# A change to a kernel

A Trainium2 kernel in Tile. Each change is traced through the code before it is run; then its result is given, and at the end why.

## The inputs

From the reference program:

~~~python
D_MODEL = 1024
BATCH = 1
SEQ = 512
DEPTH = 2
HEAD_DIM = 64
ATTN_SCALE = HEAD_DIM ** -0.5
ROPE_THETA = 10000.0
Q_BLOCK = 128
NEG_INF = -1e30
NORM_EPS = 1e-6
A_HEADS = D_MODEL // (4 * HEAD_DIM)
A_KV_HEADS = max(1, A_HEADS // 2)
A_WINDOW = 128
B_HEADS = D_MODEL // (4 * HEAD_DIM)
B_KV_HEADS = 1
CMP_STRIDE = 16
CMP_LEN = 2 * CMP_STRIDE
CMP_HIDDEN = 4 * HEAD_DIM
SLC_LEN = 64
SLC_TOPK = 16
NSA_WINDOW = 512
SLC_FORCED_SCORE = 1e9
C_HEAD_DIM = 128
C_HEADS = D_MODEL // (2 * C_HEAD_DIM)
CONV_WIDTH = 4
GDN_CHUNK = 64
D_FF_RAW = -(-8 * D_MODEL // 3)
D_FF = -(-D_FF_RAW // 256) * 256
A_Q = A_HEADS * HEAD_DIM
A_KV = A_KV_HEADS * HEAD_DIM
B_Q = B_HEADS * HEAD_DIM
B_KV = B_KV_HEADS * HEAD_DIM
B_GATES = 3 * B_HEADS
C_QK = C_HEADS * C_HEAD_DIM
MIX_WIDTH = A_Q + B_Q + C_QK
IN_SPLITS = (A_Q, A_KV, A_KV, B_Q, B_KV, B_KV, B_KV, B_KV, B_KV, B_KV, B_GATES, 3 * C_QK, C_QK, C_HEADS, C_HEADS)
IN_WIDTH = sum(IN_SPLITS)
_drawn_inputs = setup_inputs
def setup_inputs(seed: int = 0) -> dict:
    key = jax.random.key(seed)
    ks = jax.random.split(key, 24)
    f32 = jnp.float32
    L, D = DEPTH, D_MODEL
    cmp_in = CMP_LEN * HEAD_DIM
    def nrm(k, shape, scale):
        return jax.random.normal(k, shape, f32) * scale
    dt = jnp.exp(jax.random.uniform(ks[16], (L, C_HEADS), f32, math.log(1e-3), math.log(1e-1)))
    return {
        'x': nrm(ks[0], (BATCH, SEQ, D), 1.0),
        'c': nrm(ks[1], (BATCH, D), 1.0),
        'norm_mix': 1.0 + nrm(ks[2], (L, D), 0.1),
        'norm_ffn': 1.0 + nrm(ks[3], (L, D), 0.1),
        'ada_w': nrm(ks[4], (L, D, 6 * D), 0.5 * D ** -0.5),
        'ada_b': nrm(ks[5], (L, 6 * D), 0.01),
        'w_in': nrm(ks[6], (L, D, IN_WIDTH), D ** -0.5),
        'attn_sinks': nrm(ks[7], (L, A_HEADS), 1.0),
        'cmp_k_w1': nrm(ks[8], (L, cmp_in, CMP_HIDDEN), cmp_in ** -0.5),
        'cmp_k_w2': nrm(ks[9], (L, CMP_HIDDEN, HEAD_DIM), CMP_HIDDEN ** -0.5),
        'cmp_v_w1': nrm(ks[10], (L, cmp_in, CMP_HIDDEN), cmp_in ** -0.5),
        'cmp_v_w2': nrm(ks[11], (L, CMP_HIDDEN, HEAD_DIM), CMP_HIDDEN ** -0.5),
        'cmp_pe_k': nrm(ks[12], (L, CMP_LEN, HEAD_DIM), 0.1),
        'cmp_pe_v': nrm(ks[13], (L, CMP_LEN, HEAD_DIM), 0.1),
        'gdn_conv_w': nrm(ks[14], (L, CONV_WIDTH, 3 * C_QK), CONV_WIDTH ** -0.5),
        'gdn_A_log': jnp.log(jax.random.uniform(ks[15], (L, C_HEADS), f32, 1.0, 16.0)),
        'gdn_dt_bias': dt + jnp.log(-jnp.expm1(-dt)),
        'gdn_norm': 1.0 + nrm(ks[17], (L, C_HEAD_DIM), 0.1),
        'w_out': nrm(ks[18], (L, MIX_WIDTH, D), MIX_WIDTH ** -0.5),
        'w_gate_up': nrm(ks[19], (L, D, 2 * D_FF), D ** -0.5),
        'w_down': nrm(ks[20], (L, D_FF, D), D_FF ** -0.5),
        'final_norm': 1.0 + nrm(ks[21], (D,), 0.1),
    }
def setup_inputs(seed=0):
    import zlib
    import numpy as np
    out = dict(_drawn_inputs(seed))
    spreads = {}
    factors = {'ada_b': 3.952,
     'attn_sinks': 33.305,
     'cmp_k_w1': 5.295,
     'cmp_k_w2': 5.023,
     'cmp_pe_k': 8.0,
     'cmp_pe_v': 8.0,
     'gdn_A_log': 3.808,
     'gdn_norm': 3.222}
    for name, (base, spread) in spreads.items():
        noise = np.random.default_rng([zlib.crc32(name.encode()), seed]).standard_normal(out[name].shape)
        drawn = base * np.exp(spread * noise) if base else spread * noise
        out[name] = jnp.asarray(drawn.astype(out[name].dtype))
    for name, factor in factors.items():
        out[name] = (out[name] * factor).astype(out[name].dtype)
    return out
~~~

## The kernel

This version passes the check below. Parts that the changes do not touch are left out, as marked.

~~~python
from contextlib import ExitStack
import numpy as np
import concourse.bass as bass
import concourse.tile as tile
from concourse import mybir
F32 = mybir.dt.float32
F32R = mybir.dt.float32r
AF = mybir.ActivationFunctionType
OP = mybir.AluOpType
AX = mybir.AxisListType
PSUM = bass.MemoryType.PSUM
D = 1024
S = 512
DEPTH = 2
NK = 8
NB = 4
NH = 4
HD = 64
CD = 128
D_FF = 2816
NF = D_FF // 128
NCMP = 31
CMPW = 32
EPS = 1e-6
NEG = -1e30
SCALE = HD ** -0.5
AQ, AK, AV, BQ, BKC, BKS, BVS, BKW, BVW, CQKV, CZ, CAB = (
    0, 256, 384, 512, 768, 896, 960, 1024, 1088, 1164, 2700, 3212)
_CONST = {}
def _consts():
# ... lines 31 to 61 left out
    at, cols = {}, 0
    for name, a in parts.items():
        at[name] = (cols, a.shape[1])
        cols += a.shape[1]
    return np.ascontiguousarray(np.concatenate(list(parts.values()), axis=1)), at
CONSTS, CONST_AT = _consts()
def trunk(ctx, tc, I, out, dbg=None):
    nc = tc.nc
    V, A, G, T = nc.vector, nc.scalar, nc.gpsimd, nc.tensor
    dbg = dbg or {}
    cp = ctx.enter_context(tc.tile_pool(name="cp", bufs=1))
    xp = ctx.enter_context(tc.tile_pool(name="xp", bufs=1))
    b8 = ctx.enter_context(tc.tile_pool(name="b8", bufs=1))
    wr = ctx.enter_context(tc.tile_pool(name="wr", bufs=2))
    wp = ctx.enter_context(tc.tile_pool(name="wp", bufs=2))
    c8 = ctx.enter_context(tc.tile_pool(name="c8", bufs=1))
    ab = ctx.enter_context(tc.tile_pool(name="ab", bufs=3))
    s2 = ctx.enter_context(tc.tile_pool(name="s2", bufs=16))
    sm = ctx.enter_context(tc.tile_pool(name="sm", bufs=1))
    ps = ctx.enter_context(tc.tile_pool(name="ps", bufs=3, space=PSUM))
    BANKS = dict(mm=2, gd=2, tp=2, po=2)
    def P(tag, name):
        return ps.tile([128, 512], F32, tag=tag, name=name, bufs=BANKS[tag])
    SLOTS = dict(u=6, g=4, vn=1, ot=1, st=1, pt=2)
    SLOT_OF = dict(ssq="st", vn="vn", ot="ot", st="st", ptt="pt", ee="pt")
    for n in ("gsq", "dt", "td", "pq", "p64", "osq", "kd"):
        SLOT_OF[n] = "g"
    def S2(name, dt=F32):
        tag = SLOT_OF.get(name, "u")
        return s2.tile([128, 512], dt, tag=tag, name=name, bufs=SLOTS[tag])
    def B8(tag, name, shape=(128, 4, 512), dt=F32):
        n = int(np.prod(shape[1:]))
        t = b8.tile([128, 2048], dt, tag=tag, name=name)
        t = t[:, :n]
        if len(shape) == 3:
            t = t.rearrange("p (a b) -> p a b", a=shape[1])
        return t
    def small(name, n, bufs=2):
        return sm.tile([128, n], F32, tag=name, name=name, bufs=bufs)
    def mm(o, l, r, start=True, stop=True):
        return T.matmul(o, l, r, start=start, stop=stop)
    def view4(t):
        return t.rearrange("p (a b) -> p a b", a=4)
    cst = cp.tile([128, CONST_AT["eye16"][0]], F32, name="cst")
    def const(name):
        a, n = CONST_AT[name]
        return cst[:, a:a + n]
    ident = const("ident")
    nv = 113 + 8
    vrow = [S2(f"vrow{l}") for l in range(DEPTH)]
    vcol = [cp.tile([128, nv], F32, name=f"vcol{l}") for l in range(DEPTH)]
    mods = [cp.tile([128, 48], F32, name=f"mods{l}") for l in range(DEPTH)]
    na = [cp.tile([128, 8], F32, name=f"na{i}") for i in range(2 * DEPTH)]
    hsc = cp.tile([128, DEPTH, 12], F32, name="hsc")
    mhalf = cp.tile([128, 16], F32, name="mhalf")
    onesd = cp.tile([128, 2], F32, name="onesd")
    scol = cp.tile([128, 8], F32, name="scol")
    cst_ = [cp.tile([128, 128], F32, name=f"cs{j}") for j in range(2)]
    xws = [cp.tile([128, 2, 4, 32], F32, name=f"xw{j}") for j in range(2)]
    kc = cp.tile([128, 64], F32, name="kc")
    vcb = cp.tile([128, 2, 128], F32, name="vcb")
    for t in cst_ + xws + [kc, vcb]:
        G.memset(t, 0.0)
    def rows(ap, n):
        return ap.rearrange("(r c) -> r c", c=128)[:n]
    nc.sync.dma_start(cst[:, 0:128], I["consts"][:, 0:128])
    nc.sync.dma_start(vrow[0][113:121, :128], rows(I["c"][0], 8))
    def load_vrows(l):
        v = vrow[l]
        nc.sync.dma_start(v[0:8, :128], rows(I["norm_mix"][l], 8))
        nc.sync.dma_start(v[8:16, :128], rows(I["norm_ffn"][l], 8))
        nc.sync.dma_start(v[16:64, :128], rows(I["ada_b"][l], 48))
        nc.sync.dma_start(v[64:112, :128], I["gdn_conv_w"][l].rearrange("w (r c) -> (w r) c", c=128))
        nc.sync.dma_start(v[112:113, :128], rows(I["gdn_norm"][l], 1))
    load_vrows(0)
    xin = [B8(f"q{2 + j}", f"xin{j}", (128, 2, 1024)) for j in range(2)]
    for j in range(2):
        nc.sync.dma_start(xin[j], I["x"][0, 256 * j:256 * j + 256].rearrange("(b p) c -> p b c", p=128))
    V.memset(mhalf, -0.5)
    V.memset(onesd, 1.0 / D)
    def turn_vrows(l, n):
        p = P("tp", "pv")
        T.transpose(p[:, :n], vrow[l][0:n, :128], ident[0:n, 0:n])
        V.tensor_copy(vcol[l][:, :n], p[:, :n])
    turn_vrows(0, 121)
    A.activation(scol, vcol[0][:, 113:121], AF.Silu)
    def ada_raw():
        return wr.tile([128, 4, 512], F32, tag="wraw", name="araw")
    def ada_raw2():
        return ab.tile([128, 2, 512], F32, tag="ab", name="araw2")
    def ada(l, m, halves=(0, 1), tile_=ada_raw, eng=G):
        for half in halves:
            c0 = m * D + half * 512
            c = m * 8 + half * 4
            k = 0
            acc = None
            while k < NK:
                raw = tile_()
                nk = raw.shape[1]
                nc.sync.dma_start(raw, I["ada_w"][l, k * 128:(k + nk) * 128, c0:c0 + 512]
                                  .rearrange("(k p) c -> p k c", p=128))
                for kk in range(nk):
                    t = raw[:, kk]
                    if tile_ is ada_raw:
                        if k == 0:
                            acc = S2("acc")
                        o = acc
                    else:
                        o = t
                    if eng is V and k:
                        V.scalar_tensor_tensor(o, t, scol[:, k:k + 1], acc, op0=OP.mult, op1=OP.add)
                    elif eng is V:
                        V.tensor_scalar(o, t, scol[:, 0:1], None, op0=OP.mult)
                    elif k:
                        A.activation(t, t, AF.Copy, scale=scol[:, k:k + 1])
                        G.tensor_tensor(o, t, acc, op=OP.add)
                    else:
                        A.activation(o, t, AF.Copy, scale=scol[:, 0:1])
                    acc = o
                    k += 1
                yield
            p = P("tp", "pada")
            for j in range(4):
                T.transpose(p[:, j * 128:j * 128 + 128], acc[:, j * 128:j * 128 + 128], ident)
            V.tensor_reduce(mods[l][:, c:c + 4], view4(p), axis=AX.X, op=OP.add)
            V.tensor_add(mods[l][:, c:c + 4], mods[l][:, c:c + 4], vcol[l][:, 16 + c:20 + c])
            if m in (1, 4):
                i = 2 * l + (m == 4)
                g = (0 if m == 1 else 8) + half * 4
                V.scalar_tensor_tensor(na[i][:, half * 4:half * 4 + 4], mods[l][:, c:c + 4], 1.0, vcol[l][:, g:g + 4],
                                       op0=OP.add, op1=OP.mult)
    def run(g):
        for _ in g:
            pass
    HALF = (slice(0, 256), slice(256, 512))
    class Norm:
        def __init__(self, a, b, tags):
            self.a, self.b, self.tags = a, b, tags
            self.pre, self.ssq = None, S2("ssq")
        def add(self, k, sl=slice(0, 512), eng=V):
            if k == 0:
                A.activation(self.ssq[:, sl], xt[k][:, sl], AF.Square)
                return
            sq = S2("sq")
            A.activation(sq[:, sl], xt[k][:, sl], AF.Square)
            eng.tensor_tensor(self.ssq[:, sl], self.ssq[:, sl], sq[:, sl], op=OP.add)
        def stat(self, i):
            p = P("tp", "pstat")
            for b in range(2):
                mm(p[:, b:b + 1], self.ssq[:, i * 256 + b * 128:i * 256 + b * 128 + 128], onesd[:, 0:1])
            ms = small("ms", 2)
            V.tensor_scalar(ms, p[:, 0:2], EPS, None, op0=OP.add)
            rs = small("rs", 2)
            G.tensor_tensor(rs, ms, mhalf[:, 0:2], op=OP.pow)
            pb = P("po", "pbc")[:, 0:256]
            for b in range(2):
                mm(pb[:, b * 128:b * 128 + 128], rs[:, b:b + 1].to_broadcast([128, 128]), ident)
            return pb
# ... lines 220 to 236 left out
        def parts(self):
            return tuple([self.h[2 * (k // 4) + n][:, k % 4] for k in range(NK)] for n in (0, 1))
    MIX, FFN = ("h0", "h1", "q2", "q3"), ("h0", "h1", "h2", "h3")
    class Last:
        def add(self, k, sl, eng):
            pass
    def norm_mix(l):
        return Norm(na[2 * l], mods[l][:, 0:8], MIX)
    def norm_ffn(l):
        return Norm(na[2 * l + 1], mods[l][:, 24:32], FFN)
    xt = [xp.tile([128, 512], F32, name=f"x{k}") for k in range(NK)]
# ... lines 248 to 252 left out
    first = iter([(b8, t) for t in ("h0", "h1", "q0", "q1")] + [(c8, t) for t in ("ck", "cq", "cv", "cz")])
    def first_raw():
        pool, tag = next(first)
        return pool.tile([128, 4, 512], F32, tag=tag, name="araw")
    def vt_weights(l):
# ... lines 258 to 260 left out
        for k0, nk in ((0, 3), (3, 3), (6, 2)):
            raw = ab.tile([128, 1024], F32, tag="ab", name="rawt")[:, :nk * 276].rearrange("p (k c) -> p k c", k=nk)
# ... lines 263 to 285 left out
    def raw_piece(w, r0, nk, c0, n):
        raw = wr.tile([128, 2048], F32, tag="wraw", name="wraw")
        v = raw[:, :nk * n].rearrange("p (k c) -> p k c", k=nk)
        nc.sync.dma_start(v, w[r0:r0 + 128 * nk, c0:c0 + n].rearrange("(k p) c -> p k c", p=128))
        return v
    def split(src, to=None):
        nk, n = src.shape[1], src.shape[2]
        if to is not None:
            hi, lo = to
        else:
            hi, lo = (wp.tile([128, 1024], F32R, tag=t, name=t)[:, :nk * n].rearrange("p (k c) -> p k c", k=nk)
                      for t in ("whi", "wlo"))
        A.activation(hi, src, AF.Copy)
        V.tensor_tensor(lo, src, hi.bitcast(F32), op=OP.subtract)
        return hi, lo
    def product(p, w, r, c0=0, sl=slice(0, 512)):
        (wh, wl), (rh, rl) = w, r
        n = len(rh)
        for k in range(n):
            a, b = wh[:, k, c0:c0 + 128], wl[:, k, c0:c0 + 128]
            mm(p[:, sl], a, rh[k][:, sl], start=(k == 0), stop=False)
            mm(p[:, sl], a, rl[k][:, sl], start=False, stop=False)
            mm(p[:, sl], b, rh[k][:, sl], start=False, stop=(k == n - 1))
    def update(m, p, g, norm_, sl=slice(0, 512)):
        V.scalar_tensor_tensor(xt[m][:, sl], p[:, sl], g, xt[m][:, sl], op0=OP.mult, op1=OP.add)
        if norm_ is not None:
            norm_.add(m, sl, G if m < NK - 1 else V)
    def late():
        nc.sync.dma_start(cst[:, 128:], I["consts"][:, 128:CONST_AT["eye16"][0]])
        for l in range(DEPTH):
            for n, name in enumerate(("attn_sinks", "gdn_A_log", "gdn_dt_bias")):
                src = I[name]
                nc.sync.dma_start(hsc[:, l, 4 * n:4 * n + 4], bass.AP(
                    tensor=src.tensor, offset=src.offset + 4 * l, ap=[[0, 128], [1, 4]]))
        load_vrows(1)
        turn_vrows(1, 113)
    def halves(ms, tile_, then, n):
        for m in ms:
            tile_(0, m)
        after = then(0)
        for j, m in enumerate(ms):
            tile_(1, m)
            for _ in range(n if j else 1):
                next(after, None)
        run(after)
        run(then(1))
    def resident(i, k, n):
        t = c8.tile([128, 2, k, n], F32R, tag=("ck", "cq", "cv", "cz")[i], name="wres")
        return t[:, 0], t[:, 1]
    def layer(l, side, norm, vt):
        w_in = I["w_in"][l]
        vc, md = vcol[l], mods[l]
        def feed(n=2):
            for _ in range(n):
                next(side, None)
# ... lines 341 to 345 left out
        vtok = c8.tile([128, NB, 256], F32, tag="vtok", name="vtok")
# ... lines 347 to 364 left out
        A.activation(e, e, AF.Exp, scale=-1.0)
        z = small("spz", 16, 1)
        V.tensor_scalar(z, e, 2.0, None, op0=OP.add)
# ... lines 368 to 375 left out
        V.scalar_tensor_tensor(q, q, 1.0, z, op0=OP.add, op1=OP.mult)
        V.tensor_scalar(xa, xa, 0.0, None, op0=OP.max)
        V.scalar_tensor_tensor(xa, q, 2.0, xa, op0=OP.mult, op1=OP.add)
# ... lines 379 to 387 left out
        A.activation(eg, p[:, 0:48], AF.Exp)
        nca = small("nca", 16, 1)
        V.tensor_scalar(nca, p[:, 48:64], -1.0, None, op0=OP.mult)
        egc, esuf, eglast = eg[:, 0:16], eg[:, 16:32], eg[:, 32:48]
        ckv = {n: c8.tile([128, NH, S], F32, tag=n, name=n) for n in ("ck", "cq", "cv", "cz")}
        def conv(p, n, hd):
            ti = {"cq": 0, "ck": 4, "cv": 8}[n] + hd
            cw = [vc[:, 64 + 12 * w + ti:65 + 12 * w + ti] for w in range(4)]
            acc = S2("cacc")
            A.activation(acc, p, AF.Identity, scale=cw[3])
            for s in (1, 2, 3):
                V.scalar_tensor_tensor(acc[:, s:], p[:, :S - s], cw[3 - s], acc[:, s:], op0=OP.mult, op1=OP.add)
            if n != "cv":
                A.activation(ckv[n][:, hd], acc, AF.Silu)
                return
            A.activation(acc, acc, AF.Silu)
            p = P("gd", "pt")
            for c in range(NB):
                T.transpose(p[:, c * 128:c * 128 + 128], acc[:, c * 128:c * 128 + 128], ident)
            V.tensor_tensor(ckv[n][:, :, hd * 128:hd * 128 + 128], view4(p),
                            beta[:, :, hd:hd + 1].to_broadcast([128, 4, 128]), op=OP.mult)
        def pair(c0, then, first=None):
            raw = raw_piece(w_in, 0, NK, c0, 256) if first is None else first
            for j in range(2):
                w = split(raw[:, :, j * 128:j * 128 + 128])
                p = P("mm" if first is None else "gd", "pj")
                for sl in (slice(0, 512),) if first is None else HALF:
                    product(p, w, h, 0, sl)
                then(p, j)
                feed()
        def convs(n, off):
            for j in range(2):
                pair(CQKV + off + 256 * j, lambda p, i: conv(p, n, 2 * j + i), ck_raw if (n, j) == ("ck", 0) else None)
        convs("ck", 512)
        convs("cq", 0)
        ck, cq, cv, cz = ckv["ck"], ckv["cq"], ckv["cv"], ckv["cz"]
        ss = small("ss", 32, 1)
        def turn(src, c):
            p = P("gd", "pt")
            for hd in range(NH):
                T.transpose(p[:, hd * 128:hd * 128 + 128], src[:, hd, c * 128:c * 128 + 128], ident)
            return p
        def sumsq(p, dst, junk):
            A.activation(junk, p, AF.Square)
            V.tensor_reduce(dst, view4(junk), axis=AX.X, op=OP.add)
        for c in range(NB):
            p = turn(ck, c)
            j = S2("gsq")
            sumsq(p, ss[:, 4 * c:4 * c + 4], j)
            p = turn(cq, c)
            j = S2("gsq")
            sumsq(p, ss[:, 16 + 4 * c:20 + 4 * c], j)
        rr = small("rr", 32, 1)
        V.tensor_scalar(ss, ss, EPS, None, op0=OP.add)
        G.tensor_tensor(rr[:, 0:16], ss[:, 0:16], mhalf, op=OP.pow)
        G.tensor_tensor(rr[:, 16:32], ss[:, 16:32], mhalf, op=OP.pow)
        rk = rr[:, 0:16]
        cols = small("gcols", 80, 1)
        bneg, scn, kdc, rqs, qsc = (cols[:, 16 * n:16 * n + 16] for n in range(5))
        beta16 = small("beta16", 16, 1)
        V.tensor_copy(beta16.rearrange("p (b c) -> p b c", b=4), beta)
        V.scalar_tensor_tensor(bneg, rk, -1.0, beta16, op0=OP.mult, op1=OP.mult)
# ... lines 450 to 453 left out
        at = B8("q1", "at", (128, 16, 128))
        qk = B8("h2", "qk", (128, 16, 128))
        for c in range(NB):
# ... lines 457 to 462 left out
            V.tensor_tensor(view4(dt_), view4(p), const("mband")[:, 0:128].unsqueeze(1).to_broadcast([128, 4, 128]), op=OP.add)
            for hd in range(NH):
                i = 4 * c + hd
                d = dt_[:, hd * 128:hd * 128 + 128]
                A.activation(d, d, AF.Exp, bias=nca[:, i:i + 1])
            p = P("po", "pbr")
            for hd in range(NH):
                i = 4 * c + hd
                mm(p[:, hd * 128:hd * 128 + 128], bneg[:, i:i + 1].to_broadcast([128, 128]), ident)
            ee = S2("ee")
            V.tensor_tensor(ee, p, dt_, op=OP.mult)
            G.tensor_tensor(view4(dt_), view4(dt_), ident.unsqueeze(1).to_broadcast([128, 4, 128]), op=OP.add)
            for src, dst, f in ((ck, at, ee), (cq, qk, dt_)):
                p = P("gd", "pkk")
                for hd in range(NH):
                    mm(p[:, hd * 128:hd * 128 + 128], ck[:, hd, cs], src[:, hd, cs])
                for hd in range(NH):
                    i = 4 * c + hd
                    V.scalar_tensor_tensor(dst[:, i], p[:, hd * 128:hd * 128 + 128], rk[:, i:i + 1],
                                           f[:, hd * 128:hd * 128 + 128], op0=OP.mult, op1=OP.mult)
        convs("cv", 1024)
        for j in range(2):
            pair(CZ + 256 * j, lambda p, i, j=j: A.activation(cz[:, 2 * j + i], p, AF.Silu))
        lane = B8("q0", "lane", (128, 2048))
        al = lane[:, 0:512].rearrange("p (i j) -> p i j", i=16)
        a16 = lane[:, 512:768].rearrange("p (i j) -> p i j", i=16)
        xl = lane[:, 768:1024].rearrange("p (i c) -> p i c", i=16)
        pr = lane[:, 1024:1280].rearrange("p (i c) -> p i c", i=16)
        x2 = lane[:, 1280:1792].rearrange("p (x i c) -> p x i c", x=2, i=16)
        up = B8("h3", "up", (128, 16, 128))
        G.memset(up, 0.0)
        for r in range(4):
            s = slice(32 * r, 32 * r + 32)
            V.transpose(al[s].rearrange("p i (h m) -> p i h m", h=2), at[s, :, s].rearrange("p m (h i) -> p i h m", h=2))
        nc.sync.dma_start(lane[:, 768:1024], I["consts"][:, CONST_AT["eye16"][0]:])
# ... lines 498 to 500 left out
        for j in range(15):
            n = 15 - j
            G.tensor_tensor(pr[:, :n], a16[:, j + 1:, j:j + 1].to_broadcast([128, n, 16]),
                            xl[:, j:j + 1].to_broadcast([128, n, 16]), op=OP.mult)
            G.tensor_tensor(xl[:, j + 1:], xl[:, j + 1:], pr[:, :n], op=OP.add)
        for n, m_ in enumerate((m0, m1)):
# ... lines 507 to 525 left out
        V.tensor_tensor(td, p16, d16, op=OP.add)
# ... lines 527 to 563 left out
        och, ocl = B8("q0", "och", dt=F32R), B8("q1", "ocl", dt=F32R)
        st = None
        for c in range(NB):
            cs = slice(c * 128, c * 128 + 128)
            hs = [slice(hd * 128, hd * 128 + 128) for hd in range(NH)]
            r_ = cv[:, c]
            if c < NB - 1:
                p = turn(ck, c)
                kd = S2("kd")
                V.tensor_tensor(view4(kd), view4(p), kdc[:, 4 * c:4 * c + 4].unsqueeze(2).to_broadcast([128, 4, 128]),
                                op=OP.mult)
            if c:
                p = P("gd", "pks")
                for hd in range(NH):
                    mm(p[:, hs[hd]], ck[:, hd, cs], st[:, hs[hd]])
                for hd in range(NH):
                    i = 4 * c + hd
                    V.scalar_tensor_tensor(r_[:, hs[hd]], p[:, hs[hd]], scn[:, i:i + 1], r_[:, hs[hd]],
                                           op0=OP.mult, op1=OP.add)
            p = P("gd", "pvn")
            for hd in range(NH):
                mm(p[:, hs[hd]], up[:, 4 * c + hd], r_[:, hs[hd]])
            vn = S2("vn")
            A.activation(vn, p, AF.Copy)
            ot = S2("ot")
            if c:
                p = P("gd", "pqs")
                for hd in range(NH):
                    mm(p[:, hs[hd]], cq[:, hd, cs], st[:, hs[hd]])
                for hd in range(NH):
                    i = 4 * c + hd
                    A.activation(ot[:, hs[hd]], p[:, hs[hd]], AF.Identity, scale=qsc[:, i:i + 1])
            if c < NB - 1:
                p = P("gd", "psu")
                for hd in range(NH):
                    mm(p[:, hs[hd]], kd[:, hs[hd]], vn[:, hs[hd]])
                if c == 0:
                    st = S2("st")
                    V.tensor_copy(st, p)
                else:
                    for hd in range(NH):
                        i = 4 * c + hd
                        V.scalar_tensor_tensor(st[:, hs[hd]], st[:, hs[hd]], eglast[:, i:i + 1], p[:, hs[hd]],
                                               op0=OP.mult, op1=OP.add)
            p = P("gd", "pin")
            for hd in range(NH):
                mm(p[:, hs[hd]], qk[:, 4 * c + hd], vn[:, hs[hd]])
            for hd in range(NH):
                i = 4 * c + hd
                if c:
                    V.scalar_tensor_tensor(ot[:, hs[hd]], p[:, hs[hd]], rqs[:, i:i + 1], ot[:, hs[hd]],
                                           op0=OP.mult, op1=OP.add)
                else:
                    A.activation(ot[:, hs[hd]], p[:, hs[hd]], AF.Identity, scale=rqs[:, i:i + 1])
            j = S2("osq")
            so = small("so", 4)
            sumsq(ot, so, j)
            V.tensor_scalar(so, so, 1.0 / CD, EPS, op0=OP.mult, op1=OP.add)
            ro = small("ro", 4)
            G.tensor_tensor(ro, so, mhalf[:, 0:4], op=OP.pow)
            G.tensor_tensor(view4(ot), view4(ot), ro.unsqueeze(2).to_broadcast([128, 4, 128]), op=OP.mult)
            p = P("gd", "pot")
            for hd in range(NH):
                T.transpose(p[:, hs[hd]], ot[:, hs[hd]], ident)
            V.scalar_tensor_tensor(view4(j), view4(p), vc[:, 112:113], cz[:, :, cs], op0=OP.mult, op1=OP.mult)
            A.activation(och[:, :, cs], view4(j), AF.Copy)
            V.tensor_tensor(ocl[:, :, cs], view4(j), och[:, :, cs].bitcast(F32), op=OP.subtract)
        def rope(p, dst):
            w = S2("sw")
            for r in range(4):
                A.activation(w[32 * r:32 * r + 32], p[32 * (r ^ 1):32 * (r ^ 1) + 32], AF.Copy)
            V.tensor_tensor(dst, p, const("cos"), op=OP.mult)
            G.tensor_tensor(w, w, const("sin"), op=OP.mult)
            V.tensor_add(dst, dst, w)
        def stack_q(src, half, dst):
            a, b = (slice(0, 64), slice(64, 128)) if half == 0 else (slice(64, 128), slice(0, 64))
            A.activation(dst[a], src[a], AF.Copy)
            V.tensor_tensor(dst[b], src[a], dst[a].bitcast(F32), op=OP.subtract)
        def stack_k(src, half, hi, lo):
            a = slice(64 * half, 64 * half + 64)
            for b in (slice(0, 64), slice(64, 128)):
                A.activation(hi[b], src[a], AF.Copy)
            for b in (slice(0, 64), slice(64, 128)):
                V.tensor_tensor(lo[b], src[a], hi[a].bitcast(F32), op=OP.subtract)
        aq, bq, bqr = (ab.tile([128, 2, 512], F32, tag="ab", name=n) for n in ("aq", "bq", "bqr"))
        kvx = c8.tile([128, 2, 512], F32, tag="kvx", name="kvx")
        ksw = c8.tile([128, 512], F32, tag="ksw", name="ksw")
        akd = ab.tile([128, 2, 512], F32, tag="ab4", name="akd", bufs=1)
        def single(view, then):
            w = split(view)
            p = P("mm", "pj")
            product(p, w, h)
            then(p)
        def shifted(p):
            for j in range(2):
                src = p[64 * j:64 * j + 64]
                A.activation(kvx[0:64, j], src, AF.Copy)
                A.activation(kvx[64:128, j, 0:S - 1], src[:, 1:S], AF.Copy)
        def both(p, j):
            A.activation(bq[:, j], p, AF.Copy)
            rope(p, bqr[:, j])
        def rope_k(p):
            t = S2("kr")
            rope(p, t)
            for j in range(2):
                for b in range(2):
                    A.activation(akd[64 * b:64 * b + 64, j], t[64 * j:64 * j + 64], AF.Copy)
# ... lines 671 to 677 left out
        w2 = c8.tile([128, 2, 3, 64], F32, tag="w2", name="w2")
# ... lines 679 to 681 left out
        def squeeze(piece):
            raw = wr.tile([128, 2, 4, 256], F32, tag="wraw", name="craw")
# ... lines 684 to 697 left out
        raw2 = wr.tile([128, 2048], F32, tag="wraw", name="wraw")[:, :1024].rearrange("p (k c) -> p k c", k=8)
# ... lines 699 to 704 left out
        def rope_q(p, j):
            rope(p, aq[:, j])
            squeeze(2 + j)
# ... lines 708 to 722 left out
        for hd in range(NH):
            for j in range(2):
                mm(p[32 * hd:32 * hd + NCMP, 0:64], hct[:, j, 32:32 + NCMP], w2[:, j, 2], start=(j == 0), stop=(j == 1))
        for hd in range(NH):
# ... lines 727 to 729 left out
        def weights_t(pts, nkb):
            p, t = P("tp", "ppt"), S2("ptt")
            res = []
            for pt in pts:
                o = len(res) * nkb
                for kb in range(nkb):
                    T.transpose(p[:, (o + kb) * 128:(o + kb) * 128 + 128], pt[:, kb * 128:kb * 128 + 128], ident)
                res.append(t[:, o * 128:(o + nkb) * 128])
            n = len(pts) * nkb * 128
            A.activation(t[:, :n], p[:, :n], AF.Copy)
            return res
        def attend(score, order, qb, k0, mask, wgt, sink=None):
            n = (qb + 1 - k0) * 128
            mx, lsum = small("mx", 4, 4), small("lsum", 4, 4)
            pts = [None] * NH
            pack = 512 // n
            for i, hd in enumerate(order):
                if i % pack == 0:
                    pb, tb = P("mm", "psc"), S2("sc")
                p, t = (x[:, i % pack * n:i % pack * n + n] for x in (pb, tb))
                score(p, hd, slice(qb * 128, qb * 128 + 128), slice(k0 * 128, k0 * 128 + n))
                V.tensor_tensor_reduce(t, p, mask[:, mask.shape[1] - n:], 1.0, -3e38, OP.add, OP.max, mx[:, hd:hd + 1])
                pts[hd] = t
            nm = small("nm", 4, 4)
            if sink is not None:
                V.scalar_tensor_tensor(mx, sink, 1.0 / SCALE, mx, op0=OP.mult, op1=OP.max)
            V.tensor_scalar(nm, mx, -SCALE, None, op0=OP.mult)
            for hd in range(NH):
                A.activation(pts[hd], pts[hd], AF.Exp, bias=nm[:, hd:hd + 1], scale=SCALE,
                             accum_out=lsum[:, hd:hd + 1])
            if sink is not None:
                es = small("es", 4, 4)
                V.tensor_add(es, sink, nm)
                A.activation(es, es, AF.Exp)
                V.tensor_add(lsum, lsum, es)
            V.reciprocal(lsum, lsum)
            if wgt is not None:
                V.tensor_mul(lsum, lsum, wgt)
            for hd in range(NH):
                (V, G)[hd % 2].tensor_scalar(pts[hd], pts[hd], lsum[:, hd:hd + 1], None, op0=OP.mult)
            return pts
        def emit_o(po, j0, qb):
            v = po[:, 0:256].rearrange("p (a b) -> p a b", a=2)
            o = (slice(None), slice(j0, j0 + 2), slice(qb * 128, qb * 128 + 128))
            A.activation(abh[o], v, AF.Copy)
            V.tensor_tensor(abl[o], v, abh[o].bitcast(F32), op=OP.subtract)
        def mix_values(po, pts, nkb, val, start, stop):
            for j2 in range(2):
                two = pts[2 * j2:2 * j2 + 2]
                pt = weights_t(two, nkb) if nkb <= 2 else weights_t(two[:1], nkb) + weights_t(two[1:], nkb)
                for j in range(nkb):
                    for i in range(2):
                        mm(po[64 * i:64 * i + 64, 128 * j2:128 * j2 + 128], val(j, 2 * j2 + i),
                           pt[i][:, j * 128:j * 128 + 128],
                           start=(start and j2 == 0 and j == 0), stop=(stop and j2 == 1 and j == nkb - 1))
        bqs, bks, abh, abl = (B8(t, n, dt=F32R) for t, n in zip(MIX, ("bqs", "bks", "abh", "abl")))
        sink = hsc[:, l, 0:4]
        def score_a(p, hd, qs, ks):
            b = slice(64 * (hd % 2), 64 * (hd % 2) + 64)
            mm(p, aq[b, hd // 2, qs], akd[b, hd // 2, ks])
        for qb in range(NB):
            k0 = max(qb - 1, 0)
            pts = attend(score_a, (0, 2, 1, 3), qb, k0, const("mband"), None, sink)
            po = P("po", "poa")
            mix_values(po, pts, qb + 1 - k0, lambda j, hd: vtok[:, k0 + j, 64 * (hd // 2):64 * (hd // 2) + 64], True, True)
            emit_o(po, 0, qb)
        for hd in range(NH):
            stack_q(bqr[:, hd // 2], hd % 2, bqs[:, hd])
        for j in range(2):
            stack_k(ksw, j, bks[:, 2 * j], bks[:, 2 * j + 1])
        cm = const("cmask").rearrange("p (b n) -> p b n", b=NB)
        cvd = const("cvalid").rearrange("p (b n) -> p b n", b=NB)
        for qb in range(NB):
            qs_ = slice(qb * 128, qb * 128 + 128)
            pcs = P("mm", "pcs")
            for j in range(2):
                mm(pcs[:, 64 * j:64 * j + 64], bq[:, j, qs_], kc)
            t = cst_[qb % 2]
            t4 = t[:, 0:128].rearrange("p (a b) -> p a b", a=4)[:, :, 0:NCMP]
            V.tensor_tensor(t4, pcs[:, 0:128].rearrange("p (a b) -> p a b", a=4)[:, :, 0:NCMP],
                            cm[:, qb].unsqueeze(1).to_broadcast([128, 4, NCMP]), op=OP.add)
            mx, lsum = small("mx", 4, 4), small("lsum", 4, 4)
            V.tensor_reduce(mx, t4, axis=AX.X, op=OP.max)
            nm = small("nm", 4, 4)
            V.tensor_scalar(nm, mx, -SCALE, None, op0=OP.mult)
            for hd in range(NH):
                A.activation(t4[:, hd], t4[:, hd], AF.Exp, bias=nm[:, hd:hd + 1], scale=SCALE)
            V.tensor_tensor(t4, t4, cvd[:, qb].unsqueeze(1).to_broadcast([128, 4, NCMP]), op=OP.mult)
            V.tensor_reduce(lsum, t4, axis=AX.X, op=OP.add)
            V.tensor_scalar(lsum, lsum, 1e-30, None, op0=OP.max)
            V.reciprocal(lsum, lsum)
            V.tensor_mul(lsum, lsum, sg[:, qb, 0:4])
            V.tensor_tensor(t4, t4, lsum.unsqueeze(2).to_broadcast([128, 4, NCMP]), op=OP.mult)
            ptc, = weights_t([t], 1)
            po = P("po", "pob")
            for j in range(2):
                mm(po[:, 128 * j:128 * j + 128], vcb[:, j], ptc[:, 0:128], start=(j == 0), stop=False)
            for br in range(2):
                def score_b(p, hd, qs, ks):
                    mm(p, bqs[:, hd, qs], bks[:, 2 * br, ks], stop=False)
                    mm(p, bqs[:, hd, qs], bks[:, 2 * br + 1, ks], start=False)
                pts = attend(score_b, (0, 1, 2, 3), qb, 0, const("mfull"), sg[:, qb, 4 + 4 * br:8 + 4 * br])
                mix_values(po, pts, qb + 1, lambda j, hd: vtok[:, j, 128 + 64 * br:192 + 64 * br], False, br == 1)
            emit_o(po, 2, qb)
        oh = [abh[:, j] for j in range(4)] + [och[:, j] for j in range(4)]
        ol = [abl[:, j] for j in range(4)] + [ocl[:, j] for j in range(4)]
        norm = norm_ffn(l)
        for piece in range(2):
            raw = raw_piece(I["w_out"][l], 0, NK, 256 * piece, 256)
            for j in range(2):
                m = 2 * piece + j
                p = P(("mm", "gd")[j], "pw")
                product(p, split(raw[:, :, j * 128:j * 128 + 128]), (oh, ol))
                update(m, p, md[:, 16 + m:17 + m], norm)
        w = []
        for piece in range(2, 4):
            raw = raw_piece(I["w_out"][l], 0, NK, 256 * piece, 256)
            for j in range(2):
                w.append(split(raw[:, :, j * 128:j * 128 + 128], resident(len(w), 8, 128)))
        def last_tiles(i, m):
            p = P(("mm", "gd")[m % 2], "pw")
            product(p, w[m - 4], (oh, ol), 0, HALF[i])
            update(m, p, md[:, 16 + m:17 + m], norm, HALF[i])
        halves(range(4, NK), last_tiles, norm.finish, 3)
        return norm
    def ffn(l, side, norm, following, then):
# ... lines 856 to 858 left out
        def spare(n):
            return [ab.tile([128, 8, 128], F32R, tag="ab4" if n and q else "ab", bufs=1 if n and q else 3, name="wsp")
                    for q in range(2)]
        for g in range(6):
            f0, nt = max(4 * g - 2, 0), 4 if g else 2
            hh, hl = (B8(f"q{(g + 1) % 2 * 2 + j}", n, dt=F32R) for j, n in ((0, "fh"), (1, "fl")))
            for t0 in range(0, nt, 2):
                rg = raw_piece(wg, 0, NK, (f0 + t0) * 128, 256)
                ru = raw_piece(wg, 0, NK, D_FF + (f0 + t0) * 128, 256)
                for jobs in ((0, 1),) if f0 + t0 == 0 else ((0,), (1,)):
                    ws = {}
                    for j in jobs:
                        to = j and len(jobs) == 2
                        ws[j] = [split(q[:, :, j * 128:j * 128 + 128], spare(n) if to else None)
                                 for n, q in enumerate((rg, ru))]
                    for sl in HALF if len(jobs) == 2 else (slice(0, 512),):
                        for j in jobs:
                            t = t0 + j
                            pg, pu = P("mm", "pg"), P("gd", "pu")
                            product(pg, ws[j][0], h, 0, sl)
                            product(pu, ws[j][1], h, 0, sl)
                            s = S2("sil")[:, sl]
                            A.activation(s, pg[:, sl], AF.Silu)
                            V.tensor_tensor(s, s, pu[:, sl], op=OP.mult)
                            A.activation(hh[:, t, sl], s, AF.Copy)
                            V.tensor_tensor(hl[:, t, sl], s, hh[:, t, sl].bitcast(F32), op=OP.subtract)
                    for _ in range(2):
                        next(side, None)
            r = ([hh[:, t] for t in range(nt)], [hl[:, t] for t in range(nt)])
            if f0 + nt < NF:
                for c0 in range(0, D, 512):
                    raw = raw_piece(wd, f0 * 128, nt, c0, 512)
                    for c1 in range(0, 512, 256):
                        w = split(raw[:, :, c1:c1 + 256])
                        for c2 in (0, 128):
                            m = (c0 + c1 + c2) // 128
                            p = P("tp" if c2 else "po", "pd")
                            product(p, w, r, c2)
                            update(m, p, md[:, 40 + m:41 + m], None)
                    next(side, None)
                continue
            run(side)
            norm = following()
            w = []
            for c0 in range(0, D, 512):
                raw = raw_piece(wd, f0 * 128, nt, c0, 512)
                for c1 in range(0, 512, 256):
                    w.append(split(raw[:, :, c1:c1 + 256], resident(len(w), 4, 256)))
            def last_tiles(i, m):
                p = P(("po", "tp", "mm", "gd")[m % 4], "pd")
                product(p, w[m // 2], r, m % 2 * 128, HALF[i])
                update(m, p, md[:, 40 + m:41 + m], norm, HALF[i])
            halves(range(NK), last_tiles, lambda i: then(norm, i), 2)
        return norm
    def chain(*gens):
        for g in gens:
            yield from g
    def last(norm, i):
        if i == 0:
            fn = norm.fn = ab.tile([128, 1024], F32, tag="ab", name="fn")
# ... lines 919 to 921 left out
        for b in range(2 * i, 2 * i + 2):
            yield
            p2 = [P("mm", "pf"), P("gd", "pf")]
            for k in range(NK):
                T.transpose(p2[k // 4][:, 128 * (k % 4):128 * (k % 4) + 128], xt[k][:, b * 128:b * 128 + 128], ident)
            s = small("fs", 2)
            j = S2("fsq")
            for n in range(2):
                A.activation(j, p2[n], AF.Square, accum_out=s[:, n:n + 1])
            r = small("fr", 1)
            V.tensor_add(r, s[:, 0:1], s[:, 1:2])
            V.tensor_scalar(r, r, 1.0 / D, EPS, op0=OP.mult, op1=OP.add)
            G.tensor_tensor(r, r, mhalf[:, 0:1], op=OP.pow)
            o = ab.tile([128, 1024], F32, tag="ab", name="of")
            for n in range(2):
                V.scalar_tensor_tensor(o[:, 512 * n:512 * n + 512], p2[n], r[:, 0:1], fn[:, 512 * n:512 * n + 512],
                                       op0=OP.mult, op1=OP.mult)
            nc.sync.dma_start(out[0, b * 128:b * 128 + 128], o)
    for l in range(DEPTH):
        side = chain(*[ada(0, m, tile_=ada_raw2) for m in ((2, 4, 3, 5) if l == 0 else ())])
        norm = layer(l, side, norm, None if l else vt)
        run(side)
        if l < DEPTH - 1:
            side = chain(*[ada(n, m, tile_=ada_raw2) for n, m in ((1, 1), (1, 0), (1, 2), (1, 3), (1, 4), (1, 5))])
            norm = ffn(l, side, norm, lambda: norm_mix(l + 1), Norm.finish)
            run(side)
        else:
            ffn(l, iter(()), norm, Last, last)
_INS = ["x", "c", "norm_mix", "norm_ffn", "ada_w", "ada_b", "w_in", "attn_sinks", "cmp_k_w1", "cmp_k_w2", "cmp_v_w1",
        "cmp_v_w2", "cmp_pe_k", "cmp_pe_v", "gdn_conv_w", "gdn_A_log", "gdn_dt_bias", "gdn_norm", "w_out",
        "w_gate_up", "w_down", "final_norm"]
def kernel(**inputs):
    import concourse.bacc as bacc
    from concourse.bass_utils import run_bass_kernel_spmd
    nc = bacc.Bacc("TRN2", target_bir_lowering=False, num_devices=1, dynamic_dma_scratch_size=1024)
    arrays, aps = {}, {}
    for name in _INS:
        a = np.ascontiguousarray(inputs[name])
        arrays[f"in_{name}_dram"] = a
        aps[name] = nc.dram_tensor(f"in_{name}_dram", a.shape, mybir.dt.from_np(a.dtype), kind="ExternalInput").ap()
    arrays["consts_dram"] = CONSTS
    aps["consts"] = nc.dram_tensor("consts_dram", CONSTS.shape, F32, kind="ExternalInput").ap()
    out = nc.dram_tensor("out_0_dram", (1, S, D), F32, kind="ExternalOutput").ap()
# ... lines 965 to 969 left out
~~~

## The check

Each version is built for the chip and then run in the instruction-level simulator with its race detector on. The run must end, and the outputs must be finite and agree with the reference within bounds. A version can fail by a data race, a semaphore race, a deadlock, NaN or inf, wrong values, a read of memory that it has not written, or a refusal by the build. The simulator fills memory that was never written with NaN and refuses most reads of bytes that still belong to an earlier tile. Tile gives a tile its slot at its first write; tiles of one tag take their slots in the order in which the code first writes them, while other ready work may be reordered; a deadlock over slots is found when the kernel is built. The race detector takes semaphore waits and drains, with what follows from them, as order. Queue order serves between TensorE's matmuls and transposes, except in the row-tile case below; on another engine it does not order a compute instruction's write after an earlier compute instruction's read, whatever the distance. It also counts as data races, when nothing orders them, two engines on one PSUM bank and 32-partition quadrant, reads included; two matmuls from different row tiles of one tiling mode into one bank and quadrant; and two Pool instructions in which different Q7 cores both read or both write the same 16 partitions, the cores being counted from each operand's start partition. A wait on an engine's compute instruction covers its earlier compute instructions. Most reads of SBUF or PSUM bytes last written under another tensor's name are refused, padding included.

## Change 1, to the kernel above

~~~diff
--- before.py
+++ after.py
@@ -82,8 +82,8 @@
     BANKS = dict(mm=2, gd=2, tp=2, po=2)
     def P(tag, name):
         return ps.tile([128, 512], F32, tag=tag, name=name, bufs=BANKS[tag])
-    SLOTS = dict(u=6, g=4, vn=1, ot=1, st=1, pt=2)
-    SLOT_OF = dict(ssq="st", vn="vn", ot="ot", st="st", ptt="pt", ee="pt")
+    SLOTS = dict(u=6, g=4, vn=1, st=1, pt=2)
+    SLOT_OF = dict(ssq="st", vn="vn", st="st", ptt="pt", ee="pt")
     for n in ("gsq", "dt", "td", "pq", "p64", "osq", "kd"):
         SLOT_OF[n] = "g"
     def S2(name, dt=F32):
@@ -147,6 +147,9 @@
     A.activation(scol, vcol[0][:, 113:121], AF.Silu)
     def ada_raw():
         return wr.tile([128, 4, 512], F32, tag="wraw", name="araw")
+    def ada_raw3():
+        ada_raw3.n = 1 - getattr(ada_raw3, "n", 1)
+        return B8(f"q{ada_raw3.n}", "araw3")
     def ada_raw2():
         return ab.tile([128, 2, 512], F32, tag="ab", name="araw2")
     def ada(l, m, halves=(0, 1), tile_=ada_raw, eng=G):
@@ -406,7 +409,7 @@
                 T.transpose(p[:, c * 128:c * 128 + 128], acc[:, c * 128:c * 128 + 128], ident)
             V.tensor_tensor(ckv[n][:, :, hd * 128:hd * 128 + 128], view4(p),
                             beta[:, :, hd:hd + 1].to_broadcast([128, 4, 128]), op=OP.mult)
-        def pair(c0, then, first=None):
+        def pair_(c0, then, first=None):
             raw = raw_piece(w_in, 0, NK, c0, 256) if first is None else first
             for j in range(2):
                 w = split(raw[:, :, j * 128:j * 128 + 128])
@@ -415,6 +418,9 @@
                     product(p, w, h, 0, sl)
                 then(p, j)
                 feed()
+                yield
+        def pair(*args):
+            run(pair_(*args))
         def convs(n, off):
             for j in range(2):
                 pair(CQKV + off + 256 * j, lambda p, i: conv(p, n, 2 * j + i), ck_raw if (n, j) == ("ck", 0) else None)
@@ -428,7 +434,7 @@
                 T.transpose(p[:, hd * 128:hd * 128 + 128], src[:, hd, c * 128:c * 128 + 128], ident)
             return p
         def sumsq(p, dst, junk):
-            A.activation(junk, p, AF.Square)
+            A.activation(junk if len(p.shape) == 2 else view4(junk), p, AF.Square)
             V.tensor_reduce(dst, view4(junk), axis=AX.X, op=OP.add)
         for c in range(NB):
             p = turn(ck, c)
@@ -481,8 +487,6 @@
                     V.scalar_tensor_tensor(dst[:, i], p[:, hd * 128:hd * 128 + 128], rk[:, i:i + 1],
                                            f[:, hd * 128:hd * 128 + 128], op0=OP.mult, op1=OP.mult)
         convs("cv", 1024)
-        for j in range(2):
-            pair(CZ + 256 * j, lambda p, i, j=j: A.activation(cz[:, 2 * j + i], p, AF.Silu))
         lane = B8("q0", "lane", (128, 2048))
         al = lane[:, 0:512].rearrange("p (i j) -> p i j", i=16)
         a16 = lane[:, 512:768].rearrange("p (i j) -> p i j", i=16)
@@ -585,14 +589,14 @@
                 mm(p[:, hs[hd]], up[:, 4 * c + hd], r_[:, hs[hd]])
             vn = S2("vn")
             A.activation(vn, p, AF.Copy)
-            ot = S2("ot")
+            ot = cq[:, :, cs]
             if c:
                 p = P("gd", "pqs")
                 for hd in range(NH):
                     mm(p[:, hs[hd]], cq[:, hd, cs], st[:, hs[hd]])
                 for hd in range(NH):
                     i = 4 * c + hd
-                    A.activation(ot[:, hs[hd]], p[:, hs[hd]], AF.Identity, scale=qsc[:, i:i + 1])
+                    A.activation(ot[:, hd], p[:, hs[hd]], AF.Identity, scale=qsc[:, i:i + 1])
             if c < NB - 1:
                 p = P("gd", "psu")
                 for hd in range(NH):
@@ -611,23 +615,10 @@
             for hd in range(NH):
                 i = 4 * c + hd
                 if c:
-                    V.scalar_tensor_tensor(ot[:, hs[hd]], p[:, hs[hd]], rqs[:, i:i + 1], ot[:, hs[hd]],
+                    V.scalar_tensor_tensor(ot[:, hd], p[:, hs[hd]], rqs[:, i:i + 1], ot[:, hd],
                                            op0=OP.mult, op1=OP.add)
                 else:
-                    A.activation(ot[:, hs[hd]], p[:, hs[hd]], AF.Identity, scale=rqs[:, i:i + 1])
-            j = S2("osq")
-            so = small("so", 4)
-            sumsq(ot, so, j)
-            V.tensor_scalar(so, so, 1.0 / CD, EPS, op0=OP.mult, op1=OP.add)
-            ro = small("ro", 4)
-            G.tensor_tensor(ro, so, mhalf[:, 0:4], op=OP.pow)
-            G.tensor_tensor(view4(ot), view4(ot), ro.unsqueeze(2).to_broadcast([128, 4, 128]), op=OP.mult)
-            p = P("gd", "pot")
-            for hd in range(NH):
-                T.transpose(p[:, hs[hd]], ot[:, hs[hd]], ident)
-            V.scalar_tensor_tensor(view4(j), view4(p), vc[:, 112:113], cz[:, :, cs], op0=OP.mult, op1=OP.mult)
-            A.activation(och[:, :, cs], view4(j), AF.Copy)
-            V.tensor_tensor(ocl[:, :, cs], view4(j), och[:, :, cs].bitcast(F32), op=OP.subtract)
+                    A.activation(ot[:, hd], p[:, hs[hd]], AF.Identity, scale=rqs[:, i:i + 1])
         def rope(p, dst):
             w = S2("sw")
             for r in range(4):
@@ -768,9 +759,9 @@
             for hd in range(NH):
                 (V, G)[hd % 2].tensor_scalar(pts[hd], pts[hd], lsum[:, hd:hd + 1], None, op0=OP.mult)
             return pts
-        def emit_o(po, j0, qb):
+        def emit_o(po, qb):
             v = po[:, 0:256].rearrange("p (a b) -> p a b", a=2)
-            o = (slice(None), slice(j0, j0 + 2), slice(qb * 128, qb * 128 + 128))
+            o = (slice(None), slice(2, 4), slice(qb * 128, qb * 128 + 128))
             A.activation(abh[o], v, AF.Copy)
             V.tensor_tensor(abl[o], v, abh[o].bitcast(F32), op=OP.subtract)
         def mix_values(po, pts, nkb, val, start, stop):
@@ -782,17 +773,43 @@
                         mm(po[64 * i:64 * i + 64, 128 * j2:128 * j2 + 128], val(j, 2 * j2 + i),
                            pt[i][:, j * 128:j * 128 + 128],
                            start=(start and j2 == 0 and j == 0), stop=(stop and j2 == 1 and j == nkb - 1))
-        bqs, bks, abh, abl = (B8(t, n, dt=F32R) for t, n in zip(MIX, ("bqs", "bks", "abh", "abl")))
         sink = hsc[:, l, 0:4]
         def score_a(p, hd, qs, ks):
             b = slice(64 * (hd % 2), 64 * (hd % 2) + 64)
             mm(p, aq[b, hd // 2, qs], akd[b, hd // 2, ks])
+        def cz_pairs():
+            for j in range(2):
+                yield from pair_(CZ + 256 * j, lambda p, i: A.activation(cz[:, 2 * j + i], p, AF.Silu))
+        cz_tiles = cz_pairs()
         for qb in range(NB):
             k0 = max(qb - 1, 0)
             pts = attend(score_a, (0, 2, 1, 3), qb, k0, const("mband"), None, sink)
             po = P("po", "poa")
             mix_values(po, pts, qb + 1 - k0, lambda j, hd: vtok[:, k0 + j, 64 * (hd // 2):64 * (hd // 2) + 64], True, True)
-            emit_o(po, 0, qb)
+            A.activation(aq[:, :, qb * 128:qb * 128 + 128], po[:, 0:256].rearrange("p (a b) -> p a b", a=2), AF.Copy)
+            for _ in range((1, 2, 1, 0)[qb]):
+                next(cz_tiles, None)
+        def gdn_out(c):
+            cs = slice(c * 128, c * 128 + 128)
+            ot = cq[:, :, cs]
+            j = S2("osq")
+            so = small("so", 4)
+            sumsq(ot, so, j)
+            V.tensor_scalar(so, so, 1.0 / CD, EPS, op0=OP.mult, op1=OP.add)
+            ro = small("ro", 4)
+            G.tensor_tensor(ro, so, mhalf[:, 0:4], op=OP.pow)
+            G.tensor_tensor(ot, ot, ro.unsqueeze(2).to_broadcast([128, 4, 128]), op=OP.mult)
+            p = P("gd", "pot")
+            for hd in range(NH):
+                T.transpose(p[:, hd * 128:hd * 128 + 128], ot[:, hd], ident)
+            V.scalar_tensor_tensor(view4(j), view4(p), vc[:, 112:113], cz[:, :, cs], op0=OP.mult, op1=OP.mult)
+            A.activation(och[:, :, cs], view4(j), AF.Copy)
+            V.tensor_tensor(ocl[:, :, cs], view4(j), och[:, :, cs].bitcast(F32), op=OP.subtract)
+        for c in range(NB):
+            gdn_out(c)
+        bqs, bks, abh, abl = (B8(t, n, dt=F32R) for t, n in zip(MIX, ("bqs", "bks", "abh", "abl")))
+        A.activation(abh[:, 0:2], aq, AF.Copy)
+        V.tensor_tensor(abl[:, 0:2], aq, abh[:, 0:2].bitcast(F32), op=OP.subtract)
         for hd in range(NH):
             stack_q(bqr[:, hd // 2], hd % 2, bqs[:, hd])
         for j in range(2):
@@ -830,7 +847,7 @@
                     mm(p, bqs[:, hd, qs], bks[:, 2 * br + 1, ks], start=False)
                 pts = attend(score_b, (0, 1, 2, 3), qb, 0, const("mfull"), sg[:, qb, 4 + 4 * br:8 + 4 * br])
                 mix_values(po, pts, qb + 1, lambda j, hd: vtok[:, j, 128 + 64 * br:192 + 64 * br], False, br == 1)
-            emit_o(po, 2, qb)
+            emit_o(po, qb)
         oh = [abh[:, j] for j in range(4)] + [och[:, j] for j in range(4)]
         ol = [abl[:, j] for j in range(4)] + [ocl[:, j] for j in range(4)]
         norm = norm_ffn(l)
@@ -884,6 +901,8 @@
                             V.tensor_tensor(hl[:, t, sl], s, hh[:, t, sl].bitcast(F32), op=OP.subtract)
                     for _ in range(2):
                         next(side, None)
+                    if l == 0 and len(jobs) == 2:
+                        run(ada(0, 5, tile_=ada_raw3))
             r = ([hh[:, t] for t in range(nt)], [hl[:, t] for t in range(nt)])
             if f0 + nt < NF:
                 for c0 in range(0, D, 512):
@@ -938,7 +957,7 @@
                                        op0=OP.mult, op1=OP.mult)
             nc.sync.dma_start(out[0, b * 128:b * 128 + 128], o)
     for l in range(DEPTH):
-        side = chain(*[ada(0, m, tile_=ada_raw2) for m in ((2, 4, 3, 5) if l == 0 else ())])
+        side = chain(*[ada(0, m, tile_=ada_raw2) for m in ((2, 4, 3) if l == 0 else ())])
         norm = layer(l, side, norm, None if l else vt)
         run(side)
         if l < DEPTH - 1:
~~~

### Trace

1. Hunks in order.
- SLOTS/SLOT_OF: tag "ot" (one 2 KiB slot) disappears.
- `ada_raw3`: a new loader alternating b8 tags q0 and q1, 4x512 F32.
- `pair` becomes the generator `pair_` plus a wrapper that runs it out.
- `sumsq`: the activation output takes a 3-D view if the input is 3-D.
- The cz pairs leave their place after `convs("cv", 1024)`.
- GDN loop: `ot = cq[:, :, cs]`; the normalising tail is removed from the loop.
- `emit_o` is fixed to planes 2:4.
- bqs, bks, abh, abl are allocated later; attention A writes its output into `aq`; the cz tiles are stepped inside that loop; `gdn_out` runs after it; then abh/abl planes 0:2 are filled from aq.
- ffn runs `ada(0, 5)` with `ada_raw3`; m=5 leaves the layer-0 side chain.

2. Does writing `ot` destroy part of cq that is still needed? For c=0, `if c:` skips the pqs matmuls, and `A.activation(ot[:, hd], p[:, hs[hd]], AF.Identity, scale=rqs...)` writes cq columns 0:128. For c=1, four `mm(p[:, hs[hd]], cq[:, hd, cs], st[:, hs[hd]])` read columns 128:256 for all heads before ot[:, 0] is written; c=3 likewise uses 384:512 only. The other printed readers, `turn(cq, c)` and the pkk matmuls for qk, precede this loop. The write after the TensorE read is a dependency on one tile, for which Tile emits the wait. Each `ot[:, hd]` is [128,128], matching p's slice. Columns do not overlap across trips, so the state is sound.

3. `gdn_out`: `ot` has shape [128,4,128], so `sumsq` uses `view4(junk)`; the earlier calls pass a [128,512] PSUM tile and keep `junk`. `ro.unsqueeze(2).to_broadcast([128, 4, 128])` matches ot. Pool operands are all in SBUF and start at partition 0, so each Q7 core keeps its own 16 partitions. `T.transpose(p[...], ot[:, hd], ident)` reads a normal 128x128 slice. The osq tile is written by Square before the reduce, then overwritten by the gate product. These are the old operations in the old order, with the removed block's waits regenerated from the tile accesses.

4. Are all cz tiles written before gdn_out reads them? `pair_` yields once per j, two per pair, four in all. The trips make 1, 2, 1 and 0 calls of next, hence four. The yield stands after `then(p, j)` and `feed()`, so the fourth next has already issued the Silu into cz[:, 3]. The lambda's `j` is late-bound, but it is called inside the same iteration: 2j+i gives 0, 1, 2, 3. The tile is completely written.

5. Does h survive until then? h lies in h0, h1, q2, q3 (`MIX`). The printed claims between are at (q1), qk (h2), lane (q0), up (h3), och (q0), ocl (q1). The allocation `bqs, bks, abh, abl` on MIX now follows the cz pairs. `single` and the later pairs already read h after the GDN part. In the new order abh's first write comes after the last product that reads h, so the slot wait points backwards.

6. Could `feed()` inside the cz pairs deadlock on tag "ab"? aq, bq and bqr occupy its three slots, and aq lives until abl is filled; an araw2 DMA there would wait on later code. Layer 0's side chain is now m in (2,4,3): 3 x 2 halves x 4 raws = 24 yields. Each pair makes 2 feeds of 2, and ck, cq and cv are two pairs each: 6 x 4 = 24 nexts. All 24 raws are therefore issued before the GDN work. The tail (transposes and mods) runs at next 25.

7. Where does next 25 fall? The callbacks `both(p, j)` and `rope_q(p, j)` have pair's signature; their calls are in unprinted lines before attention. In the old version 32 yields met 32 nexts, cz included, so the tail fell at the same spot. If bq and bqr are written first, they and the last araw2 fit in three slots, and the tail then frees one for aq. Even if next 25 came only in the cz pair, the tail allocates no ab tile: it needs a tp bank. But aq needs a slot before then; any post-GDN pair's feed settles that, and aq itself is produced by such callbacks. Layer 1's chain is empty. No cycle follows from the printed lines.

8. Other ring slots during the interleaving. wraw has two; a cz raw stays alive across one attention trip, but no other wraw tile is taken there. whi/wlo are consumed by the product at once. mm has two banks: psc tiles of a trip are finished before pj, and pj is finished before the next psc. sc tiles do not cross trips. c8 tag "cz" has no printed claimant between the earlier raw or resident tile and the later resident(3). och and ocl are first written later than before, after lane and at; ffn tiles follow them next on q0/q1.

9. Is aq safe as output buffer? Trip qb scores read only `aq[b, hd // 2, qs]` with qs of that qb; the write covers the same columns after the four scores. For qb=1 columns 128:256 are replaced, and qb=2 reads 256:384. Keys come from akd. po[:, 0:256] as 2x128 matches aq[:, :, 128 columns]. After four trips all [128,2,512] is attention output, and `A.activation(abh[:, 0:2], aq, AF.Copy)` plus the subtract give the same hi/lo as before; both SBUF inputs start at partition 0. Planes 2:4 are filled by `emit_o(po, qb)`, so w_out reads four written planes. PSUM: attention A's po is now read by ScalarE only.

10. qb=0 puts heads from two row tiles in one psc bank. The per-head VectorE read lies between them, and Tile serialises two engines in one bank within a tensor, so the matmuls stay ordered; this code is unaltered.

11. ffn: `len(jobs) == 2` holds only for f0+t0 == 0, so ada(0,5) runs once in layer 0, at g=0. There fh/fl use q2/q3 ((0+1)%2*2 = 2), FFN h uses h0 to h3, and q0/q1 were last read as och/ocl by w_out. g=1 takes q0/q1 afterwards. Half 0: raw q0 covers k 0-3, q1 k 4-7; `o = t`, since `tile_ is ada_raw` is false. k=4 adds acc from q0's plane 3, then q1 plane 3 feeds the transposes. Half 1 reuses q0 after that add and q1 after the transposes. DMA writes all 2048 columns before any read, under the new name.

12. Does mods 40:48 arrive in time? `md[:, 40 + m:41 + m]` is first used in the g=0 wd updates, after the run call in code order, so Tile sees the write first. m=5 touches no `na`. m=2, 3 and 4 finish before norm_ffn, because side is run down in the pairs. The suspended ada(1,...) has its own acc local and holds no tp bank.

13. Weighing: no order, slot or index fault follows. The riskiest access is the feed inside the cz pairs while all ab slots are held; the (2, 4, 3) chain with its 24 nexts closes it. Unprinted parts of layer could hold a keyword call of pair or another reader of cq, but nothing shown points there. The forecast is a pass.

Verdict before the run: it passes the check (chance of passing: 89 in 100).

### Result

The version passed the check.

## Why change 1 passed

A near version deadlocked:

~~~text
DeadlockException: Deadlock detected!
Tile whi_3491 (needed by I-3493, InstActivation from kernel.py::298) is waiting for a slot of tag 'whi' (without tag= or offset=, a tile's tag is its name) of pool 'wp' (bufs=2); all of that tag's slots are held by whi_3425, whi_3456.
Tile araw2_2346 (needed by I-2347, InstDMACopy from kernel.py::161) is waiting for a slot of tag 'ab' of pool 'ab' (bufs=3); all of that tag's slots are held by aq_1971, araw2_2341, bq_1972.
Tile pcs_2937 (needed by I-2938, InstMatmult from kernel.py::102) is waiting for a slot of tag 'mm' of pool 'ps' (bufs=2); all of that tag's slots are held by psc_2853, psc_2895.
[cut]
~~~

From that version to this one:

~~~diff
--- before.py
+++ after.py
@@ -148,4 +148,7 @@
     def ada_raw():
         return wr.tile([128, 4, 512], F32, tag="wraw", name="araw")
+    def ada_raw3():
+        ada_raw3.n = 1 - getattr(ada_raw3, "n", 1)
+        return B8(f"q{ada_raw3.n}", "araw3")
     def ada_raw2():
         return ab.tile([128, 2, 512], F32, tag="ab", name="araw2")
@@ -899,4 +902,6 @@
                     for _ in range(2):
                         next(side, None)
+                    if l == 0 and len(jobs) == 2:
+                        run(ada(0, 5, tile_=ada_raw3))
             r = ([hh[:, t] for t in range(nt)], [hl[:, t] for t in range(nt)])
             if f0 + nt < NF:
@@ -953,5 +958,5 @@
             nc.sync.dma_start(out[0, b * 128:b * 128 + 128], o)
     for l in range(DEPTH):
-        side = chain(*[ada(0, m, tile_=ada_raw2) for m in ((2, 4, 3, 5) if l == 0 else ())])
+        side = chain(*[ada(0, m, tile_=ada_raw2) for m in ((2, 4, 3) if l == 0 else ())])
         norm = layer(l, side, norm, None if l else vt)
         run(side)
~~~

The easiest break is the layer-0 `side` chain meeting the moved cz pairs. Their `feed()` now runs inside attention A, while `aq` and `bq` hold slots of tag "ab" (three). `("ck", "cq", "cv")` give 3 × 8 = 24 nexts; `(2, 4, 3)` gives 3 × 2 × 4 = 24 yields. So no `araw2` is left to request there, at most the closing transposes, if no earlier pair's `feed()` has run them.

The near version kept m=5 in the chain: 32 yields, so the last 8 fall after the ck, cq and cv pairs. The message does not say which later `feed()` asked; it may be that of a left-out pair before attention A. It shows the result: `araw2_2346` waits for "ab", held by `aq_1971`, `araw2_2341`, `bq_1972`. In `ada` with `araw2`, `o = t`, so the running sum stays in the previous raw until the next raw's first add; `araw2_2341` therefore cannot go before `araw2_2346` arrives, and two slots are needed at once.

`aq` is freed only after attention A, when abh and abl are filled. Likely the transposes of attention A's `weights_t` wait behind m=5's blocked `pada` on tag "tp"; the cut message does not name that pair.

The passing version loads m=5 in `ffn` through `ada_raw3`, on q0/q1, which `och`/`ocl` have left and `fh`/`fl` take only at g=1. The deciding rule, that a tag's slots are granted in the code's first-write order, comes from the check; the cut message shows three of the waits, not the whole cycle.

On a chip. No chip run of this version is shown, and a pass in the simulator leaves that open.

The trace in hindsight. Steps 6 and 7 decided it: they put the risk on the "ab" ring and closed it with 24 yields against 24 nexts. The near run confirms the hazard they named, an `araw2` wanting a slot while `aq` and `bq` hold theirs. Step 11 correctly found q0/q1 free. Step 7 rested on left-out lines for when bq, bqr and aq are first written ("If bq and bqr are written first"), and steps 5 and 8 partly on unprinted callers. The pass settles those doubts for the build and simulator. Step 6 did not mention that `o = t` makes the chain hold two raws at once, which is what makes one free slot insufficient.

To carry over. When work that advances a background generator moves past the point where long-lived tiles fill the ring it loads into, count the generator's remaining yields against the nexts already spent. Count also how many ring slots it needs at once when its running sum lives in the previous tile.
